# A change to a kernel

A Trainium2 kernel in Tile. Each change is traced through the code before it is run; then its result is given, and at the end why.

## The inputs

From the reference program:

~~~python
D_MODEL = 1024
BATCH = 1
SEQ = 256
DEPTH = 2
CHUNK = 64
PLE_DIM = 256
N_BRANCH = 4
LN_EPS = 1e-5
DEEPNORM_ALPHA = (2 * DEPTH) ** 0.25
DEEPNORM_BETA = (8 * DEPTH) ** -0.25
SB_HEADS = 4
SB_HEAD_DIM = 64
SB_BLOCK = 128
SB_W = SB_HEADS * SB_HEAD_DIM
SG_GROUPS = 4
SG_GROUP_DIM = 64
SG_CHUNK = 128
SG_W = SG_GROUPS * SG_GROUP_DIM
CA_HEADS = 4
CA_HEAD_DIM = 64
CA_LEFT_CHUNKS = 8
CA_BAND = (CA_LEFT_CHUNKS + 1) * CHUNK
CA_REL_MAX = 256
CA_REL_SIZE = (CHUNK - 1) + CA_REL_MAX + 1
CA_W = CA_HEADS * CA_HEAD_DIM
SSD_HEADS = 8
SSD_HEAD_DIM = 64
SSD_GROUPS = 2
SSD_HPG = SSD_HEADS // SSD_GROUPS
SSD_STATE = 64
SSD_CONV = 4
SSD_CHUNK = CHUNK
SSD_INNER = SSD_HEADS * SSD_HEAD_DIM
SSD_CONV_DIM = SSD_INNER + 2 * SSD_GROUPS * SSD_STATE
D_FF = 2816
N_EXPERTS = 8
TOP_K = 2
D_FF_EXPERT = 3584
N_DENSE = (DEPTH + 1) // 2
N_MOE = DEPTH // 2
COLS_A = 3 * SB_W
COLS_B = 2 * SG_W
COLS_C = 3 * CA_W
COLS_D = SSD_INNER + SSD_CONV_DIM + SSD_HEADS
~~~

The reference program's inputs, by name, type and shape:

~~~text
x: float32 [1, 256, 1024]
p: float32 [2, 1, 256, 256]
w_in: float32 [2, 1024, 7432]
w_br_a: float32 [2, 256, 1024]
w_br_b: float32 [2, 256, 1024]
w_br_c: float32 [2, 256, 1024]
w_br_d: float32 [2, 512, 1024]
w_out: float32 [2, 1024, 1024]
sg_ln_g: float32 [2, 256]
sg_ln_b: float32 [2, 256]
sg_w: float32 [2, 4, 128, 128]
sg_b: float32 [2, 4, 128]
ca_rel_bias: float32 [2, 4, 320]
ssd_conv_w: float32 [2, 4, 768]
ssd_conv_b: float32 [2, 768]
ssd_dt_bias: float32 [2, 8]
ssd_a_log: float32 [2, 8]
ssd_d: float32 [2, 8]
ssd_norm_g: float32 [2, 512]
ln1_g: float32 [2, 1024]
ln1_b: float32 [2, 1024]
ffn_w_gate: float32 [1, 1024, 2816]
ffn_w_up: float32 [1, 1024, 2816]
ffn_w_down: float32 [1, 2816, 1024]
moe_router: float32 [1, 1024, 8]
moe_w_gate: float32 [1, 8, 1024, 3584]
moe_w_up: float32 [1, 8, 1024, 3584]
moe_w_down: float32 [1, 8, 3584, 1024]
ple_w_gate: float32 [2, 1024, 1024]
ple_w_proj: float32 [2, 256, 1024]
ln2_g: float32 [2, 1024]
ln2_b: float32 [2, 1024]
~~~

## The kernel

This version passes the check below. Parts that the changes do not touch are left out, as marked.

~~~python
import math
from contextlib import ExitStack
import concourse.bass as bass
import concourse.tile as tile
from concourse import mybir
from concourse._compat import with_exitstack
from concourse.masks import make_identity
F32 = mybir.dt.float32
F32R = mybir.dt.float32r
I32 = mybir.dt.int32
AF = mybir.ActivationFunctionType
ALU = mybir.AluOpType
AX = mybir.AxisListType
PSUM = bass.MemoryType.PSUM
P = 128
D = 1024
KD = D // P
DEPTH = 2
SEQ = 256
TT = SEQ // P
HD = 64
FF = 2816
NE = 8
FE = 3584
FC = 512
NCH = FE // FC
ALPHA = (2 * DEPTH) ** 0.25
EPS = 1e-5
GC = math.sqrt(2.0 / math.pi)
GA = 0.044715
NEG = -1e30
BIG = 3e38
SET_ACT = "silu_and_others"
SET_EXP = "natural_log_exp_and_others"
C_CW, C_CB, C_DS, C_NG, C_DB, C_AL, NPRM = 0, 24, 30, 34, 38, 46, 54
UN = 1024
UW = 1056
RAW, MRAW, RING = 6, 8, 5
SK = 4
TAIL = 7
class Pair:
    def __init__(self, hi, lo):
        self.hi, self.lo = hi, lo
    def __getitem__(self, idx):
        return Pair(self.hi[idx], self.lo[idx])
    def view(self, pattern, **kw):
        return Pair(self.hi.rearrange(pattern, **kw), self.lo.rearrange(pattern, **kw))
class ActTables:
    def __init__(self, tc):
        self.tc, self.nc = tc, tc.nc
        self.pre, self.cur = None, []
    def _after(self, inst, name):
        self.tc.add_manual_dep(
            inst,
            name,
            mybir.DependencyInfo(mybir.DependencyClass.NoSync, mybir.DependencyReason.DATA),
            reason="activation table order",
        )
    def use(self, set_name):
        pre = self.nc.scalar.preload_act_table_set(set_name).ins
        for i in self.cur:
            self._after(pre, i.name)
        if self.pre is not None:
            self._after(pre, self.pre.name)
        self.pre, self.cur = pre, []
    def __call__(self, out, in_, func, **kw):
        i = self.nc.scalar.activation(out, in_, func, **kw).ins
        self._after(i, self.pre.name)
        self.cur.append(i)
@with_exitstack
def trunk_kernel(ctx: ExitStack, tc: tile.TileContext, a: dict, out: bass.AP, layers=DEPTH, tap=None):
    nc = tc.nc
    act = ActTables(tc)
    mm = nc.tensor.matmul
    const = ctx.enter_context(tc.tile_pool(name="const", bufs=1))
    ring = ctx.enter_context(tc.tile_pool(name="ring", bufs=1))
    base = ctx.enter_context(tc.tile_pool(name="base", bufs=2))
    psum = ctx.enter_context(tc.tile_pool(name="psum", bufs=4, space=PSUM))
    def pst(name):
        return psum.tile([P, 512], F32, tag="stream", name=name)
    def psa(name):
        return psum.tile([P, 512], F32, tag="acc", name=name)
    def split(src, hi, lo):
        nc.scalar.copy(hi, src)
        nc.vector.tensor_tensor(lo, src, hi.bitcast(F32), op=ALU.subtract)
    spare = []
    count = [0]
    def load(src, n=UN, keep=None):
        count[0] += 1
        if spare and count[0] % (RAW + MRAW) >= RAW:
            raw = spare[0].tile([P, UN], F32, tag="mraw", name="mraw", bufs=MRAW)
        else:
            raw = ring.tile([P, UW], F32, tag="raw", name="raw", bufs=RAW)
        nc.sync.dma_start(raw[:, :n], src)
        if keep is None:
            hi = ring.tile([P, UW], F32R, tag="hi", name="hi", bufs=RING)
            lo = ring.tile([P, UW], F32R, tag="lo", name="lo", bufs=RING)
        else:
            hi = keep.tile([P, UN], F32R, tag="khi", name="khi", bufs=SK)
            lo = keep.tile([P, UN], F32R, tag="klo", name="klo", bufs=SK)
        split(raw[:, :n], hi[:, :n], lo[:, :n])
        return Pair(hi[:, :n], lo[:, :n])
    def wmm(o, w, x, first, last):
        mm(o, w.hi, x.hi, start=first, stop=False, skip_group_check=True)
        mm(o, w.hi, x.lo, start=False, stop=False, skip_group_check=True)
        mm(o, w.lo, x.hi, start=False, stop=last, skip_group_check=True)
    def tmm(o, x, w, first, last):
        mm(o, x.hi, w.hi, start=first, stop=False, skip_group_check=True)
        mm(o, x.hi, w.lo, start=False, stop=False, skip_group_check=True)
        mm(o, x.lo, w.hi, start=False, stop=last, skip_group_check=True)
    def m1(o, l, r, first=True, last=True):
        mm(o, l, r, start=first, stop=last, skip_group_check=True)
    xT = Pair(
        base.tile([P, KD, SEQ], F32R, tag="xhi", name="xhi"),
        base.tile([P, KD, SEQ], F32R, tag="xlo", name="xlo"),
    )
    def load_xT(k0, n):
        raw = ring.tile([P, UW], F32, tag="raw", name="raw", bufs=RAW)
        nc.sync.dma_start(raw[:, : n * SEQ], a["xT"][:, k0 : k0 + n, :])
        r = raw[:, : n * SEQ].rearrange("p (k t) -> p k t", k=n)
        split(r, xT.hi[:, k0 : k0 + n, :], xT.lo[:, k0 : k0 + n, :])
    load_xT(0, 2)
    ident = const.tile([P, P], F32, name="ident")
    make_identity(nc, ident)
    tri = const.tile([P, 3, P], F32, name="tri")
    nc.gpsimd.memset(tri, 1.0)
    lim = const.tile([P, 3, P], F32, name="lim")
    nc.gpsimd.memset(lim, BIG)
    tris = const.tile([P, P], F32, name="tris")
    nc.gpsimd.memset(tris, 1.0)
    negtri = const.tile([P, P], F32, name="negtri")
    nc.gpsimd.memset(negtri, -1.0)
    negone = const.tile([P, P], F32, name="negone")
    nc.gpsimd.memset(negone, -1.0)
    one = const.tile([P, P], F32, name="one")
    nc.gpsimd.memset(one, 1.0)
    mean = const.tile([P, P], F32, name="mean")
    nc.gpsimd.memset(mean, 1.0 / 256.0)
    epst = const.tile([P, 1], F32, name="epst")
    nc.gpsimd.memset(epst, EPS)
    half = const.tile([P, 1], F32, name="half")
    nc.gpsimd.memset(half, -0.5)
    def sel(t, base_, cm, step, fill):
        nc.gpsimd.affine_select(
            t, t, pattern=[[step, P]], base=base_, channel_multiplier=cm, compare_op=ALU.is_ge, fill=fill
        )
    for j in (0, 2):
        sel(tri[:, j, :], 0, -1, 1, 0.0)
        sel(lim[:, j, :], -1, -1, 1, NEG)
    sel(tris, -1, -1, 1, 0.0)
    sel(negtri, 0, 1, -1, 0.0)
    lower = const.tile([P, NE, NE], F32, name="lower")
    nc.gpsimd.memset(lower, 1.0)
    nc.gpsimd.affine_select(
        lower, lower, pattern=[[1, NE], [-1, NE]], base=-1, channel_multiplier=0, compare_op=ALU.is_ge, fill=0.0
    )
    iota = const.tile([P, P], F32, name="iota")
    nc.gpsimd.iota(iota, pattern=[[1, P]], base=0, channel_multiplier=0, allow_small_or_imprecise_dtypes=True)
    tri0 = tri[:, 0, :]
    tri3 = tri.rearrange("p a b -> p (a b)")
    lim3 = lim.rearrange("p a b -> p (a b)")
    act.use(SET_ACT)
    x = const.tile([P, TT, D], F32, name="x")
    prm = const.tile([P, DEPTH, NPRM], F32, name="prm")
    def rsqrt_small(v, n, eps, pool):
        ve = pool.tile([P, n], F32, tag="rs0", name="rs0")
        r = pool.tile([P, n], F32, tag="rs1", name="rs1")
        q = pool.tile([P, n], F32, tag="rs2", name="rs2")
        g = nc.gpsimd
        g.tensor_scalar(ve, v, eps, None, op0=ALU.add)
        g.tensor_tensor(r, ve, half.to_broadcast([P, n]) if n > 1 else half, op=ALU.pow)
        g.tensor_tensor(q, r, r, op=ALU.mult)
        g.tensor_tensor(q, q, ve, op=ALU.mult)
        g.tensor_scalar(q, q, -0.5, 1.5, op0=ALU.mult, op1=ALU.add)
        g.tensor_tensor(r, r, q, op=ALU.mult)
        return r
    def layer_norm(res, dst, g, b, pool):
        st = pool.tile([P, 2, 6], F32, tag="lnst", name="lnst")
        for h in range(2):
            nc.vector.bn_stats(st[:, h, :], res[:, h * 512 : (h + 1) * 512])
        mv = pool.tile([P, 2], F32, tag="lnmv", name="lnmv")
        nc.vector.bn_aggr(mv, st)
        r = rsqrt_small(mv[:, 1:2], 1, EPS, pool)
        for h in range(2):
            s = slice(h * 512, (h + 1) * 512)
            nc.vector.scalar_tensor_tensor(
                dst[:, s], res[:, s], mv[:, 0:1], g[:, s], op0=ALU.subtract, op1=ALU.mult
            )
            nc.vector.scalar_tensor_tensor(dst[:, s], dst[:, s], r, b[:, s], op0=ALU.mult, op1=ALU.add)
    def transpose_split(src, t, dst):
        for h in range(2):
            ps = psa("xtp")
            for j in range(4):
                k = h * 4 + j
                nc.tensor.transpose(ps[:, j * P : (j + 1) * P], src[:, k * P : (k + 1) * P], ident)
            split(
                ps.rearrange("p (k t) -> p k t", k=4),
                dst.hi[:, h * 4 : h * 4 + 4, t * P : (t + 1) * P],
                dst.lo[:, h * 4 : h * 4 + 4, t * P : (t + 1) * P],
            )
    class Mixers:
        def __init__(self, l, wk, mix):
            self.l, self.wk, self.mix = l, wk, mix
            t = lambda shape, name: wk.tile(shape, F32, name=name, tag=name)
# ... lines 205 to 214 left out
            self.y = Pair(
                mix.tile([P, 10, SEQ], F32R, name="yhi", tag="yhi"),
                mix.tile([P, 10, SEQ], F32R, name="ylo", tag="ylo"),
            )
        def col(self, c):
            return self.prm[:, c : c + 1]
        def feat(self, unit, o, xT):
            w = load(a["w_feat"][self.l, unit]).view("p (k c) -> p k c", k=KD)
            for k in range(KD):
                wmm(o, w[:, k, :], xT[:, k, :], k == 0, k == KD - 1)
        def tok(self, items, hook=None):
            xT = self.xT
            ws = []
            for t in range(TT):
                for n, (src, cols, outs) in enumerate(items):
                    if t == 0:
                        ws.append([])
                    for u in range(2):
                        if t == 0:
                            ws[n].append(load(src[u], 4 * cols).view("p (k c) -> p k c", k=4))
                            if hook:
                                hook()
# ... lines 237 to 240 left out
        def project_tok(self, xT, hook):
# ... lines 242 to 251 left out
            for t in range(TT):
                nc.scalar.copy(self.vc[:, t, :], vc[t][:, :256])
                nc.vector.tensor_tensor(
                    self.dt[:, t, :], vc[t][:, 256:264], self.prm[:, C_DB : C_DB + 8], op=ALU.add
                )
            self.gelu2(vb, self.v.rearrange("p a b -> p (a b)"))
            self.tok([(a["w_va"][l], 256, [(va[:, 0:256], True), (va[:, 256:512], False)])])
            nc.scalar.copy(self.va.rearrange("p a b -> p (a b)"), va)
        def project_feat(self):
            l, xT = self.l, self.xT
            for i in range(6):
                ps = pst("pxbc")
                self.feat(i, ps[:, :SEQ], xT)
                self.conv(i, ps)
            for i in range(4):
                ps = pst("pz")
                self.feat(6 + i, ps[:, :SEQ], xT)
                act(self.sz[:, i, :], ps[:, :SEQ], AF.Silu)
            ps = pst("pu")
            for i in range(2):
                self.feat(10 + i, ps[:, i * SEQ : (i + 1) * SEQ], xT)
            self.gelu2(ps, self.u.rearrange("p a b -> p (a b)"))
        def pair_out(self, unit, dst, scale):
            ps = pst("pqk")
            for i in range(2):
                self.feat(unit + i, ps[:, i * SEQ : (i + 1) * SEQ], self.xT)
            nc.vector.tensor_scalar(dst.rearrange("p a b -> p (a b)"), ps, scale, None, op0=ALU.mult)
        def conv(self, i, ps):
            c = self.wk.tile([P, SEQ], F32, tag="cv", name="cv", bufs=2)
            nc.scalar.activation(
                c, ps[:, :SEQ], AF.Identity, bias=self.col(C_CB + i), scale=self.col(C_CW + 18 + i)
            )
            for j in range(3):
                s = 3 - j
                nc.vector.scalar_tensor_tensor(
                    c[:, s:], ps[:, : SEQ - s], self.col(C_CW + 6 * j + i), c[:, s:], op0=ALU.mult, op1=ALU.add
                )
            act(self.xbc[:, i, :], c, AF.Silu)
        def gelu2(self, ps, dst):
            s = self.wk.tile([P, 512], F32, tag="w512", name="w512", bufs=2)
            nc.scalar.activation(s, ps, AF.Square, scale=math.sqrt(GA))
            nc.vector.scalar_tensor_tensor(s, s, 1.0, ps, op0=ALU.add, op1=ALU.mult)
            act(s, s, AF.Tanh, scale=GC)
            nc.vector.scalar_tensor_tensor(dst, s, 1.0, ps, op0=ALU.add, op1=ALU.mult)
        def ssd_dt(self):
            wk = self.wk
            n = TT * 8
            dt = self.dt.rearrange("p a b -> p (a b)")
            w = lambda name: wk.tile([P, n], F32, tag=name, name=name)
            ab, e, s2, q = w("dta"), w("dte"), w("dts"), w("dtq")
            nc.vector.scalar_tensor_tensor(ab, dt, -1.0, dt, op0=ALU.mult, op1=ALU.max)
            act(e, ab, AF.Exp, scale=-1.0)
            nc.vector.tensor_scalar(ab, e, 2.0, None, op0=ALU.add)
            nc.vector.reciprocal(ab, ab)
            nc.vector.tensor_tensor(e, e, ab, op=ALU.mult)
            nc.vector.tensor_tensor(s2, e, e, op=ALU.mult)
            nc.vector.tensor_scalar(q, s2, 1.0 / 15.0, None, op0=ALU.mult)
            for m in (13, 11, 9, 7, 5, 3):
                nc.vector.scalar_tensor_tensor(q, q, 1.0 / m, s2, op0=ALU.add, op1=ALU.mult)
            nc.vector.scalar_tensor_tensor(q, q, 1.0, e, op0=ALU.add, op1=ALU.mult)
            nc.vector.tensor_scalar(dt, dt, 0.0, None, op0=ALU.max)
            nc.vector.scalar_tensor_tensor(dt, q, 2.0, dt, op0=ALU.mult, op1=ALU.add)
            ea = wk.tile([P, 8], F32, tag="ea", name="ea")
            act(ea, self.prm[:, C_AL : C_AL + 8], AF.Exp)
            self.da = wk.tile([P, TT, 8], F32, tag="da", name="da")
            for t in range(TT):
                nc.vector.scalar_tensor_tensor(
                    self.da[:, t, :], self.dt[:, t, :], -1.0, ea, op0=ALU.mult, op1=ALU.mult
                )
            ps = psa("pacs")
            m1(ps[:, 0:16], tri0, self.da.rearrange("p a b -> p (a b)"))
            m1(ps[:, 16:24], one, self.da[:, 0, :])
            self.acs = wk.tile([P, 24], F32, tag="acs", name="acs")
            nc.vector.tensor_copy(self.acs, ps[:, :24])
            self.off = wk.tile([P, 8], F32, tag="off", name="off")
            nc.vector.tensor_tensor(self.off, self.acs[:, 16:24], self.acs[:, 0:8], op=ALU.subtract)
            self.xdt = wk.tile([P, TT, 512], F32, tag="xdt", name="xdt")
            for t in range(TT):
                ps = psa("pxs")
                for i in range(4):
                    nc.tensor.transpose(
                        ps[:, i * P : (i + 1) * P], self.xbc[:, i, t * P : (t + 1) * P], ident
                    )
                nc.vector.tensor_tensor(
                    self.xdt[:, t, :].rearrange("p (h d) -> p h d", d=HD),
                    ps.rearrange("p (h d) -> p h d", d=HD),
                    self.dt[:, t, :].unsqueeze(2).to_broadcast([P, 8, HD]),
                    op=ALU.mult,
                )
            self.st = [wk.tile([P, 384], F32, tag="sp", name="st", bufs=2) for g in range(2)]
            for g in range(2):
                b = 64 * g
                bt, ct = self.xbc[b : b + 64, 4, :], self.xbc[b : b + 64, 5, :]
                ps = psa("pst")
                m1(ps[:, 0:256], bt[:, 0:P], ct, True, True)
                m1(ps[:, 256:384], bt[:, P:SEQ], ct[:, P:SEQ], False, True)
                nc.vector.tensor_tensor(self.st[g], ps[:, :384], tri3, op=ALU.mult)
        def ssd_pair(self, i):
            wk = self.wk
            ab = psa("pabc")
            for j in range(2):
                for t in range(TT):
                    h = 2 * i + j
                    m1(
                        ab[:, (2 * j + t) * P : (2 * j + t + 1) * P],
                        self.da[:, t, h : h + 1].to_broadcast([P, P]),
                        tri0,
                        j + t == 0,
                    )
            yp = psa("pyd")
            for j in range(2):
                h = 2 * i + j
                e = wk.tile([P, 384], F32, tag="e", name="e", bufs=2)
                for c, src, sc, op in (
                    (0, 2 * j, self.acs[:, h : h + 1], ALU.subtract),
                    (1, 2 * j + 1, self.off[:, h : h + 1], ALU.add),
                    (2, 2 * j + 1, self.acs[:, 8 + h : 9 + h], ALU.subtract),
                ):
                    nc.vector.tensor_scalar(
                        e[:, c * P : (c + 1) * P], ab[:, src * P : (src + 1) * P], sc, 0.0, op0=op, op1=ALU.min
                    )
                act(e, e, AF.Exp)
                nc.vector.tensor_tensor(e, e, self.st[h // 4], op=ALU.mult)
                b = 64 * j
                xd = self.xdt[:, :, h * HD : (h + 1) * HD]
                m1(yp[b : b + 64, 0:256], xd[:, 0, :], e[:, 0:256], True, False)
                m1(yp[b : b + 64, P:SEQ], xd[:, 1, :], e[:, 256:384], False, True)
            y = self.yd[:, i, :]
            nc.vector.scalar_tensor_tensor(
                y, self.xbc[:, i, :], self.col(C_DS + i), yp[:, :SEQ], op0=ALU.mult, op1=ALU.add
            )
            nc.vector.tensor_tensor(y, y, self.sz[:, i, :], op=ALU.mult)
        def ssd(self):
            wk = self.wk
            self.ssd_dt()
            self.yd = self.xbc[:, 0:4, :]
            ms = psa("pms")
            for i in range(4):
                self.ssd_pair(i)
                if i % 2 == 0:
                    sq = wk.tile([P, 2, SEQ], F32, tag="w512", name="sq", bufs=2)
                nc.scalar.activation(sq[:, i % 2, :], self.yd[:, i, :], AF.Square)
                if i % 2:
                    nc.vector.tensor_tensor(sq[:, 0, :], sq[:, 0, :], sq[:, 1, :], op=ALU.add)
                    m1(ms[:, (i // 2) * SEQ : (i // 2 + 1) * SEQ], mean, sq[:, 0, :], i == 1, True)
            r = wk.tile([P, 512], F32, tag="w512", name="w512", bufs=2)
            w = wk.tile([P, 512], F32, tag="w512", name="w512", bufs=2)
            act(w, ms, AF.Ln, bias=epst)
            act(r, w, AF.Exp, scale=-0.5)
            nc.vector.tensor_tensor(w, r, r, op=ALU.mult)
            nc.vector.scalar_tensor_tensor(w, ms, EPS, w, op0=ALU.add, op1=ALU.mult)
# ... lines 403 to 405 left out
                g = i // 2
                y = self.yd[:, i, :]
                nc.vector.scalar_tensor_tensor(
                    y, y, self.col(C_NG + i), r[:, g * SEQ : (g + 1) * SEQ], op0=ALU.mult, op1=ALU.mult
                )
            split(self.yd, self.y.hi[:, 6:10, :], self.y.lo[:, 6:10, :])
        def stick(self):
            wk = self.wk
            for i in range(2):
                yp = psa("pya")
                for j in range(2):
                    h, b = 2 * i + j, 64 * j
                    q, k = self.qa[b : b + 64, i, :], self.ka[b : b + 64, i, :]
                    z = psa("pza")
                    m1(z[:, 0:256], k[:, 0:P], q, True, False)
                    m1(z[:, 256:384], k[:, P:SEQ], q[:, P:SEQ], False, False)
                    z3 = z[:, :384]
                    sp = wk.tile([P, 3, P], F32, tag="sp", name="sp", bufs=2)
                    s = sp.rearrange("p a b -> p (a b)")
                    nc.scalar.activation(s, z3, AF.Abs)
                    act(s, s, AF.Exp, scale=-1.0)
                    act(s, s, AF.Ln, bias=1.0)
                    nc.vector.scalar_tensor_tensor(s, z3, 0.0, s, op0=ALU.max, op1=ALU.add)
                    nc.vector.tensor_tensor(
                        sp[:, 0:3:2, :], sp[:, 0:3:2, :], tris.unsqueeze(1).to_broadcast([P, 2, P]), op=ALU.mult
                    )
                    m1(z[:, 0:256], negtri, s[:, 0:256], False, False)
                    m1(z[:, P:SEQ], negone, s[:, 256:384], False, False)
                    m1(z[:, 256:384], negtri, s[:, 256:384], False, True)
                    e = wk.tile([P, 384], F32, tag="e", name="e", bufs=2)
                    nc.vector.tensor_tensor(e, z3, lim3, op=ALU.min)
                    act(e, e, AF.Exp)
                    v = self.va[:, :, h * HD : (h + 1) * HD]
                    m1(yp[b : b + 64, 0:256], v[:, 0, :], e[:, 0:256], True, False)
                    m1(yp[b : b + 64, P:SEQ], v[:, 1, :], e[:, 256:384], False, True)
                split(yp[:, :SEQ], self.y.hi[:, i, :], self.y.lo[:, i, :])
        def gating(self):
            wk = self.wk
            l = self.l
            nc.sync.dma_start(self.sgln, a["sgln"][l])
            nc.sync.dma_start(self.sgw, a["sgw"][l])
            sgb = wk.tile([P, 2, P], F32, tag="sgb", name="sgb")
            nc.sync.dma_start(sgb, a["sgb"][l])
            nc.vector.tensor_tensor(
                self.sgw, self.sgw, tri0.unsqueeze(1).to_broadcast([P, 4, P]), op=ALU.mult
            )
            mv = wk.tile([P, TT, 2], F32, tag="sgmv", name="sgmv")
            for t in range(TT):
                st = wk.tile([P, 6], F32, tag="sgst", name="sgst")
                nc.vector.bn_stats(st, self.v[:, t, :])
                nc.vector.bn_aggr(mv[:, t, :], st)
            r = rsqrt_small(mv[:, :, 1], TT, 4.0 * EPS, wk)
            for t in range(TT):
                v = self.v[:, t, :]
                nc.vector.scalar_tensor_tensor(
                    v, v, mv[:, t, 0:1], self.sgln[:, 0, :], op0=ALU.subtract, op1=ALU.mult
                )
                nc.vector.scalar_tensor_tensor(
                    v, v, r[:, t : t + 1], self.sgln[:, 1, :], op0=ALU.mult, op1=ALU.add
                )
            for i in range(2):
                ps = psa("pyb")
                for j in range(2):
                    g, b = 2 * i + j, 64 * j
                    for t in range(TT):
                        o = ps[b : b + 64, t * P : (t + 1) * P]
                        m1(o, self.v[:, t, g * 64 : (g + 1) * 64], self.sgw[:, g, :], t == 0, True)
                u = self.u[:, i, :]
                mx = wk.tile([P, SEQ], F32, tag="cv", name="mxd", bufs=2)
                nc.vector.tensor_tensor(
                    mx.rearrange("p (t s) -> p t s", t=TT),
                    ps[:, :SEQ].rearrange("p (t s) -> p t s", t=TT),
                    sgb[:, i, :].unsqueeze(1).to_broadcast([P, TT, P]),
                    op=ALU.add,
                )
                nc.vector.scalar_tensor_tensor(u, u, 0.5, mx, op0=ALU.mult, op1=ALU.mult)
                split(u, self.y.hi[:, 2 + i, :], self.y.lo[:, 2 + i, :])
        def band(self):
            wk = self.wk
            self.rel = wk.tile([P, 4, 256], F32, tag="xdt", name="rel")
            nc.sync.dma_start(self.rel, a["rel"][self.l])
            nc.vector.memset(self.rel[0:64, :, 192:256], NEG)
            for i in range(2):
                yp = psa("pyc")
                for j in range(2):
                    h, b = 2 * i + j, 64 * j
                    q, k = self.qc[b : b + 64, i, :], self.kc[b : b + 64, i, :]
                    ps = psa("psc")
                    m1(ps[:, 0:P], q[:, 0:P], k[:, 0:P], True, True)
                    m1(ps[:, P:384], q[:, P:SEQ], k, False, True)
                    s = wk.tile([P, 384], F32, tag="sp", name="sc", bufs=2)
                    m = wk.tile([P, 6], F32, tag="scm", name="scm", bufs=2)
                    for t, (lo, hi) in enumerate(((0, P), (P, 384))):
# ... lines 499 to 503 left out
                        )
                        act(
                            s[:, lo:hi], s[:, lo:hi], AF.Exp, bias=m[:, t : t + 1], accum_out=m[:, 2 + t : 3 + t]
                        )
                        nc.vector.reciprocal(m[:, 4 + t : 5 + t], m[:, 2 + t : 3 + t])
                        nc.vector.tensor_scalar(
                            s[:, lo:hi], s[:, lo:hi], m[:, 4 + t : 5 + t], None, op0=ALU.mult
                        )
                    tp = psa("ptp")
                    for c in range(3):
                        nc.tensor.transpose(tp[:, c * P : (c + 1) * P], s[:, c * P : (c + 1) * P], ident)
                    pt = wk.tile([P, 384], F32, tag="e", name="e", bufs=2)
                    nc.scalar.copy(pt, tp[:, :384])
                    v = self.vc[:, :, h * HD : (h + 1) * HD]
                    m1(yp[b : b + 64, 0:256], v[:, 0, :], pt[:, 0:256], True, False)
                    m1(yp[b : b + 64, P:SEQ], v[:, 1, :], pt[:, 256:384], False, True)
                split(yp[:, :SEQ], self.y.hi[:, 4 + i, :], self.y.lo[:, 4 + i, :])
    def gates(mx, f, xT, mix):
        t = mix.tile([P, 4, SEQ], F32, tag="t", name="t", bufs=5)
        for c in range(2):
            ps = pst("pg")
            for b in range(2):
                mx.feat(20 + 4 * f + 2 * c + b, ps[:, b * SEQ : (b + 1) * SEQ], xT)
            d = t[:, 2 * c : 2 * c + 2, :].rearrange("p a b -> p (a b)")
            if f < 4:
                nc.vector.tensor_copy(d, ps)
                act(d, d, AF.Tanh, scale=0.5)
            else:
                act(d, ps, AF.Tanh, scale=0.5)
        return t
    class Stream:
        def __init__(self, src):
            self.src, self.u, self.w = src, -1, None
        def get(self, i):
            if i // 8 != self.u:
                self.u = i // 8
                self.w = load(self.src[self.u])
            return self.w[:, (i % 8) * P : (i % 8 + 1) * P]
    def branches(mx, br, f, t, mg, mix):
        ps = [pst("pbr0"), pst("pbr1")]
        j = 0
        for b, n in enumerate((2, 2, 2, 4)):
            o = ps[b // 2][:, (b % 2) * SEQ : (b % 2 + 1) * SEQ]
# ... lines 547 to 562 left out
    def wide(acc, xs, w, t, first, last):
        for h in range(2):
            tmm(acc[t][h], xs, w[:, h * 512 : (h + 1) * 512], first, last)
    def accs(name, alloc=psa):
        return [[alloc(f"{name}{t}{h}") for h in range(2)] for t in range(TT)]
    def dense_ffn(l, x, xT, fp):
# ... lines 569 to 571 left out
        def down(f):
            wd[f] = load(a["ffn_down"][f], keep=fp if f >= nf - SK else None)
            if f < nf - TAIL:
                for t in range(TT):
                    wide(dacc, hs[f][:, t * P : (t + 1) * P], wd[f], t, f == 0, False)
        for f in range(nf):
# ... lines 578 to 584 left out
            g = fp.tile([P, SEQ], F32, tag="g", name="g", bufs=2)
            act(g, ps[0], AF.Silu)
            nc.vector.tensor_tensor(g, g, ps[1], op=ALU.mult)
            hs[f] = Pair(
                fp.tile([P, SEQ], F32R, tag="hhi", name="hhi", bufs=TAIL + 1),
                fp.tile([P, SEQ], F32R, tag="hlo", name="hlo", bufs=TAIL + 1),
# ... lines 591 to 601 left out
    class Route:
        def __init__(self, l, xT, fp):
            t = lambda name, shape=(P, TT, NE): fp.tile(list(shape), F32, name=name, tag=name)
            wr = Pair(fp.tile([P, KD, NE], F32R, name="wrhi"), fp.tile([P, KD, NE], F32R, name="wrlo"))
# ... lines 606 to 611 left out
            lT = fp.tile([NE, SEQ], F32, name="lT", tag="oh", bufs=2)
            nc.vector.tensor_copy(lT, ps[:NE, :SEQ])
            ps = psa("plg")
            for i in range(TT):
                nc.tensor.transpose(ps[:, i * NE : (i + 1) * NE], lT[:, i * P : (i + 1) * P], ident[:NE, :NE])
            lg = t("lg")
            nc.vector.tensor_copy(lg, ps[:, : TT * NE].rearrange("p (t e) -> p t e", t=TT))
            c = t("rc")
            four = (P, TT, NE, NE)
            gt, eq = t("gt", four), t("eq", four)
            lj = lg.unsqueeze(2).to_broadcast(list(four))
            le = lg.unsqueeze(3).to_broadcast(list(four))
            nc.vector.tensor_tensor(eq, lj, le, op=ALU.is_equal)
            nc.vector.tensor_tensor(gt, lj, le, op=ALU.is_gt)
            nc.vector.tensor_tensor(eq, eq, lower.unsqueeze(1).to_broadcast(list(four)), op=ALU.mult)
            nc.vector.tensor_tensor(gt, gt, eq, op=ALU.add)
            nc.vector.tensor_reduce(c, gt, axis=AX.X, op=ALU.add)
            self.sel, self.gate, self.rank = t("rsel"), t("rgate"), t("rrank")
            nc.vector.tensor_scalar(self.sel, c, 1.5, None, op0=ALU.is_lt)
            ps = psa("prk")
            m1(ps[:, 0:NE], tris, self.sel[:, 0, :], True, True)
            m1(ps[:, NE : 2 * NE], one, self.sel[:, 0, :], False, False)
            m1(ps[:, NE : 2 * NE], tris, self.sel[:, 1, :], False, True)
            m1(ps[:, 2 * NE : 3 * NE], one, self.sel[:, 0, :], False, False)
            m1(ps[:, 2 * NE : 3 * NE], one, self.sel[:, 1, :], False, True)
            nc.vector.tensor_copy(self.rank, ps[:, : 2 * NE].rearrange("p (t e) -> p t e", t=TT))
            self.lg, self.tot, self.fp = lg, ps, fp
        def gates(self):
            lg, fp = self.lg, self.fp
            most = fp.tile([P, 1], F32, name="most")
            nc.vector.tensor_reduce(most, self.tot[:, 2 * NE : 3 * NE], axis=AX.X, op=ALU.max)
            self.cnt = fp.tile([P, 1], I32, name="cnt")
            nc.vector.tensor_copy(self.cnt, most)
            m = fp.tile([P, TT], F32, name="rm")
            wide_m = m.unsqueeze(2).to_broadcast([P, TT, NE])
            nc.vector.tensor_reduce(m, lg, axis=AX.X, op=ALU.max)
            nc.vector.tensor_tensor(lg, lg, wide_m, op=ALU.subtract)
            act.use(SET_EXP)
            act(lg, lg, AF.Exp)
            act.use(SET_ACT)
            nc.vector.tensor_tensor(lg, lg, self.sel, op=ALU.mult)
            nc.vector.tensor_reduce(m, lg, axis=AX.X, op=ALU.add)
            nc.vector.reciprocal(m, m)
            nc.vector.tensor_tensor(self.gate, lg, wide_m, op=ALU.mult)
    def onehot(dst, rank, sel_):
        nc.vector.tensor_scalar(dst, iota, rank, sel_, op0=ALU.is_equal, op1=ALU.mult)
    def gather(oh, xt, n, dst):
        per = 512 // n
        for part, o in ((xt.hi, dst.hi), (xt.lo, dst.lo)):
            for k0 in range(0, KD, per):
                ps = psa("pga")
                for j in range(per):
                    k = k0 + j
                    for t in range(TT):
                        m1(
                            ps[:, j * n : (j + 1) * n],
                            part[:, t, k * P : (k + 1) * P],
# ... lines 669 to 674 left out
                if part is xt.hi:
                    nc.scalar.copy(d, p3)
                else:
                    nc.vector.tensor_copy(d, p3)
    class Expert:
        def __init__(self, wg, wu, wd, xg, fp):
            self.w, self.wd, self.xg, self.fp = (wg, wu), wd, xg, fp
            self.ps, self.h, self.hT = {}, None, None
            self.acc = None
        def proj(self, c, which):
            ps = pst("pe" + "gu"[which])
# ... lines 686 to 691 left out
            if which == 1:
                h = self.fp.tile([P, FC], F32, tag="g", name="eh", bufs=2)
                act(h, self.ps[0, c], AF.Silu)
                nc.vector.tensor_tensor(h, h, ps, op=ALU.mult)
                self.h = h
        def turn(self, c):
            h, ps = self.h, psa("pht")
            for j in range(FC // P):
                nc.tensor.transpose(ps[:, j * P : (j + 1) * P], h[:, j * P : (j + 1) * P], ident)
            self.hT = Pair(
                self.fp.tile([P, FC], F32R, tag="ethi", name="ethi", bufs=2),
                self.fp.tile([P, FC], F32R, tag="etlo", name="etlo", bufs=2),
            )
            split(ps, self.hT.hi, self.hT.lo)
# ... lines 706 to 719 left out
        def combine(self, oh, gate, x):
            y = Pair(
                self.fp.tile([P, D], F32R, tag="pp", name="eyhi", bufs=2),
                self.fp.tile([P, D], F32R, tag="pp", name="eylo", bufs=2),
            )
            ps = psa("poht")
            for t in range(TT):
                nc.tensor.transpose(ps[:, t * P : (t + 1) * P], oh[:, t, :].bitcast(F32), ident)
            ohT = self.fp.tile([P, SEQ], F32R, tag="ohT", name="ohT", bufs=2)
            nc.scalar.copy(ohT, ps[:, :SEQ])
            for h in range(2):
                s = slice(h * 512, (h + 1) * 512)
                split(self.acc[h], y.hi[:, s], y.lo[:, s])
            for t in range(TT):
                for h in range(2):
                    s = slice(h * 512, (h + 1) * 512)
                    ps = psa("pcb")
                    o = ohT[:, t * P : (t + 1) * P]
                    m1(ps, o, y.hi[:, s], True, False)
                    m1(ps, o, y.lo[:, s], False, True)
                    nc.vector.scalar_tensor_tensor(
                        x[:, t, s], ps, gate[:, t : t + 1], x[:, t, s], op0=ALU.mult, op1=ALU.add
                    )
    def moe(l, x, xt, fp, route, between):
        ohs, xgs = {}, {}
        def prepare(q):
            ohs[q] = fp.tile([P, TT, 2, P], F32R, tag="oh", name="oh", bufs=2)
            for t in range(TT):
                for j in range(2):
                    e = 2 * q + j
                    onehot(ohs[q][:, t, j, :], route.rank[:, t, e : e + 1], route.sel[:, t, e : e + 1])
            xgs[q] = Pair(
                base.tile([P, KD, SEQ], F32R, tag="xhi", name="xghi"),
                base.tile([P, KD, SEQ], F32R, tag="xlo", name="xglo"),
            )
            gather(ohs[q].rearrange("p t j s -> p t (j s)"), xt, 2 * P, xgs[q])
        def make(e):
            q, j = divmod(e, 2)
            return Expert(
                a["moe_gate"][e],
                a["moe_up"][e],
                a["moe_down"][e],
                xgs[q][:, :, j * P : (j + 1) * P],
                fp,
            )
# ... lines 765 to 770 left out
        for n, (e, c) in enumerate(steps):
            if c == NCH - 3 and e % 2 == 1 and e + 1 < NE:
                prepare(e // 2 + 1)
            if (e, c) == (0, 4):
                between()
            nxt = steps[n + 1] if n + 1 < len(steps) else None
            if nxt and nxt[1] == 0:
                ex[nxt[0]] = make(nxt[0])
# ... lines 779 to 786 left out
    def moe_rest(l, x, xt, fp, route):
        nc.vector.tensor_scalar(route.rank, route.rank, -float(P), None, op0=ALU.add)
        with tc.For_i(0, NE, 1) as e:
            oh = fp.tile([P, TT, P], F32R, tag="oh", name="oh2", bufs=2)
            for t in range(TT):
                onehot(oh[:, t, :], route.rank[:, t, 0:1], route.sel[:, t, 0:1])
            xg = Pair(
                base.tile([P, KD, P], F32R, tag="xhi", name="xghi"),
                base.tile([P, KD, P], F32R, tag="xlo", name="xglo"),
# ... lines 796 to 805 left out
            for v in (route.rank, route.sel, route.gate):
                s = fp.tile([P, TT, NE - 1], F32, tag="sh", name="sh")
                nc.vector.tensor_copy(s, v[:, :, 1:NE])
                nc.vector.tensor_copy(v[:, :, 0 : NE - 1], s)
    for l in range(layers):
        mixctx = ExitStack()
        mix = mixctx.enter_context(tc.tile_pool(name=f"mix{l}", bufs=1))
        with tc.tile_pool(name=f"wk{l}", bufs=1) as wk:
            mx = Mixers(l, wk, mix)
            rest = [2, 4, 6] if l == 0 else []
            def hook():
                while rest:
                    load_xT(rest.pop(0), 2)
                    if not rest:
                        nc.sync.dma_start(prm, a["prm"])
            mx.project_tok(xT, hook)
            mx.project_feat()
            praw = ring.tile([P, UW], F32, tag="raw", name="praw", bufs=RAW)
            nc.sync.dma_start(praw[:, :512], a["pT"][l].rearrange("p k t -> p (k t)"))
            pT = Pair(
                base.tile([P, 512], F32R, tag="phi", name="phi", bufs=1),
                base.tile([P, 512], F32R, tag="plo", name="plo", bufs=1),
            )
            split(praw[:, :512], pT.hi, pT.lo)
            pT = pT.view("p (k t) -> p k t", k=2)
            act.use(SET_EXP)
            mx.ssd()
            mx.pair_out(12, mx.qa, 0.125)
# ... lines 834 to 838 left out
            mx.gating()
            act.use(SET_ACT)
            if l == 0:
                nc.sync.dma_start(x, a["x"].rearrange("(a p) d -> p a d", p=P))
                nc.vector.tensor_scalar(x, x, ALPHA, None, op0=ALU.mult)
            if tap:
                tap("y", l, mx.y)
            ts = [gates(mx, f, xT, mix) for f in range(4)]
            br = Stream(a["w_br"][l])
            mg = Pair(
                base.tile([P, KD, SEQ], F32R, tag="xhi", name="mhi"),
                base.tile([P, KD, SEQ], F32R, tag="xlo", name="mlo"),
# ... lines 851 to 853 left out
            def proj_out(k):
                wo[k] = load(a["w_out"][l, k])
                if k < KD - SK:
                    for t in range(TT):
                        wide(acc, mg[:, k, t * P : (t + 1) * P], wo[k], t, k == 0, False)
# ... lines 859 to 871 left out
        with tc.tile_pool(name=f"ff{l}", bufs=1) as fp:
# ... lines 873 to 877 left out
            pp = [
                fp.tile([P, TT, 512], F32, tag="pp", name="pp", bufs=2),
                fp.tile([P, TT, 512], F32, tag="pp1", name="pp1"),
            ]
            for t in range(TT):
                for h in range(2):
                    nc.scalar.activation(pp[h][:, t, :], pacc[t][h], AF.Identity, scale=0.5)
            def norm_rows(n):
                r = fp.tile([P, 2, D], F32, tag="lng", name="lng")
                nc.sync.dma_start(r, a["lnp"][l, n : n + 2].rearrange("n p d -> p n d"))
                return r
            lng = norm_rows(0)
            xT = Pair(
                base.tile([P, KD, SEQ], F32R, tag="xhi", name="xhi"),
                base.tile([P, KD, SEQ], F32R, tag="xlo", name="xlo"),
# ... lines 893 to 899 left out
            def gated(h, fresh, apart):
                us, os = [], [pst("pgt0"), pst("pgt1")]
                def unit(t, u):
                    for j in range(2):
                        k = 2 * u + j
                        tmm(os[t], xT[:, k, t * P : (t + 1) * P], us[u][:, j, :], k == 0, k == KD - 1)
# ... lines 906 to 913 left out
                for t in range(TT):
                    g = fp.tile([P, 512], F32, tag="g", name="pg", bufs=2)
                    act(g, os[t], AF.Tanh, scale=0.5)
                    p = pp[h][:, t, :]
                    xs = x[:, t, h * 512 : (h + 1) * 512]
# ... lines 919 to 925 left out
            if l % 2:
                route = Route(l, xT, fp)
                xt = Pair(
                    fp.tile([P, TT, D], F32R, name="xthi"), fp.tile([P, TT, D], F32R, name="xtlo")
# ... lines 930 to 935 left out
            else:
                nc.vector.tensor_scalar(x[:, :, 512:], x[:, :, 512:], ALPHA, None, op0=ALU.mult)
            if tap:
                tap("x1", l, x)
            if l % 2 == 0:
                dense_ffn(l, x, xT, fp)
            else:
                with tc.tile_pool(name="mraw", bufs=1) as mraw:
# ... lines 944 to 946 left out
            if l + 1 < layers:
                xT = Pair(
                    base.tile([P, KD, SEQ], F32R, tag="xhi", name="xhi"),
                    base.tile([P, KD, SEQ], F32R, tag="xlo", name="xlo"),
                )
            def finish():
                for t in range(TT):
                    if l + 1 == layers:
                        xo = fp.tile([P, D], F32, tag="pp", name="xo", bufs=2)
                        layer_norm(x[:, t, :], xo, lng[:, 0, :], lng[:, 1, :], fp)
                        nc.sync.dma_start(out[t * P : (t + 1) * P, :], xo)
                    else:
                        layer_norm(x[:, t, :], x[:, t, :], lng[:, 0, :], lng[:, 1, :], fp)
                        transpose_split(x[:, t, :], t, xT)
            finish()
            if l + 1 < layers:
                nc.vector.tensor_scalar(x, x, ALPHA, None, op0=ALU.mult)
            elif l % 2:
                cnt = nc.values_load(route.cnt[0:1, 0:1], min_val=0, max_val=SEQ)
# ... lines 966 to 968 left out
def lay_out(np, i):
    f = {k: np.asarray(v) for k, v in i.items()}
    c = np.ascontiguousarray
    L = DEPTH
# ... lines 973 to 977 left out
    def units(m, cols):
        t = m.reshape(*m.shape[:-2], KD, P, m.shape[-1])
        return np.stack(
            [t[..., s : s + P].swapaxes(-3, -2).reshape(*m.shape[:-2], P, KD * P) for s in cols], axis=-3
        )
# ... lines 983 to 990 left out
    def halves(m):
        n = m.shape[-1]
        return c(m.reshape(L, 2, 4, P, n).transpose(0, 1, 3, 2, 4).reshape(L, 2, P, 4 * n))
# ... lines 994 to 1012 left out
    def tiles(v):
        return v.reshape(L, -1, P).transpose(0, 2, 1)
    rows = lambda v: np.broadcast_to(v[:, None, :], (L, P, v.shape[-1]))
    a["prm"] = c(
        np.concatenate(
# ... lines 1018 to 1030 left out
    a["sgb"] = c(np.repeat(f["sg_b"], 64, axis=1).reshape(L, 2, P, P).transpose(0, 2, 1, 3))
    q = np.arange(P)[:, None]
    k = np.arange(P)[None, :]
    idx = np.concatenate([np.clip(P + q - k, -63, 256), np.clip(q - k, -63, 256)], axis=1) + 63
    a["rel"] = c(f["ca_rel_bias"][:, :, idx].transpose(0, 2, 1, 3))
    a["lnp"] = c(np.stack([rows(f[n]) for n in ("ln1_g", "ln1_b", "ln2_g", "ln2_b")], axis=1))
    return a
def kernel(**inputs):
# ... lines 1039 to 1043 left out
    aps = {
        n: nc.dram_tensor(f"in_{n}", v.shape, mybir.dt.from_np(v.dtype), kind="ExternalInput").ap()
        for n, v in arrays.items()
    }
    out = nc.dram_tensor("out_0_dram", (SEQ, D), F32, kind="ExternalOutput").ap()
# ... lines 1049 to 1053 left out
~~~

## The check

Each version is built for the chip and then run in the instruction-level simulator with its race detector on. The run must end, and the outputs must be finite and agree with the reference within bounds. A version can fail by a data race, a semaphore race, a deadlock, NaN or inf, wrong values, a read of memory that it has not written, or a refusal by the build. The simulator fills memory that was never written with NaN and refuses most reads of bytes that still belong to an earlier tile. Tile gives a tile its slot at its first write; tiles of one tag take their slots in the order in which the code first writes them, while other ready work may be reordered; a deadlock over slots is found when the kernel is built.

## Change 1, to the kernel above

~~~diff
--- before.py
+++ after.py
@@ -29,7 +29,6 @@
 GC = math.sqrt(2.0 / math.pi)
 GA = 0.044715
 NEG = -1e30
-BIG = 3e38
 SET_ACT = "silu_and_others"
 SET_EXP = "natural_log_exp_and_others"
 C_CW, C_CB, C_DS, C_NG, C_DB, C_AL, NPRM = 0, 24, 30, 34, 38, 46, 54
@@ -124,8 +123,8 @@
     make_identity(nc, ident)
     tri = const.tile([P, 3, P], F32, name="tri")
     nc.gpsimd.memset(tri, 1.0)
-    lim = const.tile([P, 3, P], F32, name="lim")
-    nc.gpsimd.memset(lim, BIG)
+    mask = const.tile([P, 3, P], F32R, name="mask")
+    nc.gpsimd.memset(mask.bitcast(F32), 0.0)
     tris = const.tile([P, P], F32, name="tris")
     nc.gpsimd.memset(tris, 1.0)
     negtri = const.tile([P, P], F32, name="negtri")
@@ -146,7 +145,7 @@
         )
     for j in (0, 2):
         sel(tri[:, j, :], 0, -1, 1, 0.0)
-        sel(lim[:, j, :], -1, -1, 1, NEG)
+        sel(mask[:, j, :], -1, -1, 1, NEG)
     sel(tris, -1, -1, 1, 0.0)
     sel(negtri, 0, 1, -1, 0.0)
     lower = const.tile([P, NE, NE], F32, name="lower")
@@ -158,7 +157,9 @@
     nc.gpsimd.iota(iota, pattern=[[1, P]], base=0, channel_multiplier=0, allow_small_or_imprecise_dtypes=True)
     tri0 = tri[:, 0, :]
     tri3 = tri.rearrange("p a b -> p (a b)")
-    lim3 = lim.rearrange("p a b -> p (a b)")
+    mask3 = mask.rearrange("p a b -> p (a b)")
+    identr = const.tile([P, P], F32R, name="identr")
+    nc.scalar.copy(identr, ident)
     act.use(SET_ACT)
     x = const.tile([P, TT, D], F32, name="x")
     prm = const.tile([P, DEPTH, NPRM], F32, name="prm")
@@ -275,7 +276,7 @@
             ps = pst("pqk")
             for i in range(2):
                 self.feat(unit + i, ps[:, i * SEQ : (i + 1) * SEQ], self.xT)
-            nc.vector.tensor_scalar(dst.rearrange("p a b -> p (a b)"), ps, scale, None, op0=ALU.mult)
+            nc.scalar.activation(dst.rearrange("p a b -> p (a b)"), ps, AF.Identity, scale=scale)
         def conv(self, i, ps):
             c = self.wk.tile([P, SEQ], F32, tag="cv", name="cv", bufs=2)
             nc.scalar.activation(
@@ -321,10 +322,10 @@
             ps = psa("pacs")
             m1(ps[:, 0:16], tri0, self.da.rearrange("p a b -> p (a b)"))
             m1(ps[:, 16:24], one, self.da[:, 0, :])
-            self.acs = wk.tile([P, 24], F32, tag="acs", name="acs")
-            nc.vector.tensor_copy(self.acs, ps[:, :24])
+            self.nacs = wk.tile([P, 16], F32, tag="nacs", name="nacs")
+            nc.vector.tensor_scalar(self.nacs, ps[:, :16], -1.0, None, op0=ALU.mult)
             self.off = wk.tile([P, 8], F32, tag="off", name="off")
-            nc.vector.tensor_tensor(self.off, self.acs[:, 16:24], self.acs[:, 0:8], op=ALU.subtract)
+            nc.vector.tensor_tensor(self.off, ps[:, 16:24], self.nacs[:, 0:8], op=ALU.add)
             self.xdt = wk.tile([P, TT, 512], F32, tag="xdt", name="xdt")
             for t in range(TT):
                 ps = psa("pxs")
@@ -362,16 +363,13 @@
             for j in range(2):
                 h = 2 * i + j
                 e = wk.tile([P, 384], F32, tag="e", name="e", bufs=2)
-                for c, src, sc, op in (
-                    (0, 2 * j, self.acs[:, h : h + 1], ALU.subtract),
-                    (1, 2 * j + 1, self.off[:, h : h + 1], ALU.add),
-                    (2, 2 * j + 1, self.acs[:, 8 + h : 9 + h], ALU.subtract),
+                for c, src, bias in (
+                    (0, 2 * j, self.nacs[:, h : h + 1]),
+                    (1, 2 * j + 1, self.off[:, h : h + 1]),
+                    (2, 2 * j + 1, self.nacs[:, 8 + h : 9 + h]),
                 ):
-                    nc.vector.tensor_scalar(
-                        e[:, c * P : (c + 1) * P], ab[:, src * P : (src + 1) * P], sc, 0.0, op0=op, op1=ALU.min
-                    )
-                act(e, e, AF.Exp)
-                nc.vector.tensor_tensor(e, e, self.st[h // 4], op=ALU.mult)
+                    act(e[:, c * P : (c + 1) * P], ab[:, src * P : (src + 1) * P], AF.Exp, bias=bias)
+                nc.vector.scalar_tensor_tensor(e, e, 1.0, self.st[h // 4], op0=ALU.min, op1=ALU.mult)
                 b = 64 * j
                 xd = self.xdt[:, :, h * HD : (h + 1) * HD]
                 m1(yp[b : b + 64, 0:256], xd[:, 0, :], e[:, 0:256], True, False)
@@ -420,21 +418,17 @@
                     m1(z[:, 0:256], k[:, 0:P], q, True, False)
                     m1(z[:, 256:384], k[:, P:SEQ], q[:, P:SEQ], False, False)
                     z3 = z[:, :384]
-                    sp = wk.tile([P, 3, P], F32, tag="sp", name="sp", bufs=2)
-                    s = sp.rearrange("p a b -> p (a b)")
+                    m1(z3, identr, mask3, False, False)
+                    s = wk.tile([P, 384], F32, tag="sp", name="sp", bufs=2)
                     nc.scalar.activation(s, z3, AF.Abs)
                     act(s, s, AF.Exp, scale=-1.0)
                     act(s, s, AF.Ln, bias=1.0)
                     nc.vector.scalar_tensor_tensor(s, z3, 0.0, s, op0=ALU.max, op1=ALU.add)
-                    nc.vector.tensor_tensor(
-                        sp[:, 0:3:2, :], sp[:, 0:3:2, :], tris.unsqueeze(1).to_broadcast([P, 2, P]), op=ALU.mult
-                    )
                     m1(z[:, 0:256], negtri, s[:, 0:256], False, False)
                     m1(z[:, P:SEQ], negone, s[:, 256:384], False, False)
                     m1(z[:, 256:384], negtri, s[:, 256:384], False, True)
                     e = wk.tile([P, 384], F32, tag="e", name="e", bufs=2)
-                    nc.vector.tensor_tensor(e, z3, lim3, op=ALU.min)
-                    act(e, e, AF.Exp)
+                    act(e, z3, AF.Exp)
                     v = self.va[:, :, h * HD : (h + 1) * HD]
                     m1(yp[b : b + 64, 0:256], v[:, 0, :], e[:, 0:256], True, False)
                     m1(yp[b : b + 64, P:SEQ], v[:, 1, :], e[:, 256:384], False, True)
@@ -526,7 +520,7 @@
                 mx.feat(20 + 4 * f + 2 * c + b, ps[:, b * SEQ : (b + 1) * SEQ], xT)
             d = t[:, 2 * c : 2 * c + 2, :].rearrange("p a b -> p (a b)")
             if f < 4:
-                nc.vector.tensor_copy(d, ps)
+                nc.scalar.copy(d, ps)
                 act(d, d, AF.Tanh, scale=0.5)
             else:
                 act(d, ps, AF.Tanh, scale=0.5)
~~~

### Trace

1. The diff in order.
   - `BIG` is removed.
   - `lim` (F32) becomes `mask` (F32R, [128,3,128]), zeroed through a bitcast, and the `sel` loop for j = 0 and 2 now writes `mask`.
   - `lim3` becomes `mask3`, and a new `identr` (F32R, [128,128]) is written by a scalar copy.
   - `pair_out` moves its PSUM evacuation from vector to `nc.scalar.activation(... AF.Identity, scale=scale)`.
   - `ssd_dt`: `acs` [P,24] becomes `nacs` [P,16], negated, and `off` now reads PSUM.
   - `ssd_pair`: three clamped subtractions and one Exp become three biased Exps, then `min 1.0` and a multiply.
   - `stick`: one more matmul into `z`; the `tris` multiply and the `lim3` clamp go.
   - `gates`: `tensor_copy` becomes `nc.scalar.copy`.

2. Names. `BIG` was used only for `lim`, and `lim3` only in `stick`; both uses are gone. `tris` is still used in `Route`. All printed readers of `self.acs` (the `off` line and three in `ssd_pair`) are rewritten. Lines 403 to 405 are left out; they sit after the pairs, in the normalisation. No stale name remains in the printed lines.

3. `mask` contents. `sel(t, -1, -1, 1, NEG)` keeps an element where -1 - p + q >= 0, that is q > p, and otherwise writes -1e30. At p=0, q=0 is masked and q=1 kept; at p=127 every q is masked. Block j=1 keeps the zeros of the memset. All 384 columns are written before the matmul, by `memset(mask.bitcast(F32), 0.0)` and then `affine_select`. The bitcast names the same tile, so Tile orders the writes. No unwritten bytes.

4. Does the build accept these F32R writers? `identr` is written by a scalar copy into F32R, the form `split` uses for `hi`. Blocks 0 and 2 have an F32R output from `affine_select`. Block 1 is written only as F32, with 0.0, whose bits are the same under any rounding. A check that every producer of an F32R operand declares F32R would object to the memset; the Trainium skill does not say such a check exists. This stays as a residual build risk.

5. PSUM accumulation in `z`. `m1(z[:, 0:256], ..., True, False)` clears the bank's bits on four quadrants and sets columns 0 to 255. `m1(z[:, 256:384], ..., False, False)` finds clear bits and overwrites. `m1(z3, identr, mask3, False, False)` then finds all 384 set and adds. The Trainium skill's PSUM page gives exactly this rule: without `first_mm`, add where the bit is set, overwrite where clear. Output is 128 partitions by 384 columns, 1536 bytes, within one 2 KiB bank. Matmuls complete in program order.

6. Could the mask produce NaN? Each product is 1.0 times a mask entry or 0 times a finite one, so nothing but the entry is added. At a masked element z is about -1e30: Abs gives 1e30, Exp of -1e30 gives 0, Ln(1+0) gives 0, max(z,0) gives 0, so s = 0. That equals the old multiply by `tris`. Unmasked elements receive +0, and block 1 is untouched, as before.

7. The later matmuls `negtri`, `negone`, `negtri` add finite sums to z. A masked element stays near -1e30 and `act(e, z3, AF.Exp)` gives 0, as the old clamp did. An unmasked one is z minus softplus terms that include its own, hence not positive apart from rounding. Tile serialises the Abs and max reads against the adjoining TensorE writes to the bank. Equivalent.

8. `ssd_dt`. The multiply reads `ps[:, :16]` with -1.0, giving -acs for both tiles. `off` = `ps[:, 16:24]` + `nacs[:, 0:8]` = total - acs0, the old value. One tensor input is in PSUM and one in SBUF, as the PSUM page requires of VectorE.

9. `ssd_pair`, i=0, j=0, h=0: c=0 reads ab block 0 with bias `nacs[:,0]`; c=1 reads block 1 with `off[:,0]`; c=2 reads block 1 with `nacs[:,8]`. At i=1, j=1, h=3: blocks 2, 3, 3 and biases 3, 3, 11. Last, i=3, j=1, h=7: biases 7, 7, 15, and 15 is the last of 16 columns. All 384 columns of `e` are written before the vector read. min(exp(x),1) equals exp(min(x,0)).

10. Can Exp overflow now? In diagonal blocks below causality x = acs[t]-acs[s] is positive, up to the summed |da| over 128 steps. Past about 88 the result is +inf. `min 1.0` turns inf into 1.0 before the multiply by `st`, which is 0 there, so no inf × 0 is formed. The off-diagonal block has x <= 0. The remaining exposure is a check that objects to inf inside `e`; the size of x depends on input data not printed.

11. Activation tables. Identity and Copy run outside `act`, but the Trainium skill's ScalarE page places copy and identity in every set. The three Exps go through `act` after `act.use(SET_EXP)`. `scalar.copy(identr, ident)` precedes `act.use(SET_ACT)`, as the first `split` does.

12. `gates`: the copy writes `d`, then Tanh reads and overwrites it on the same engine; Tile supplies the RAW wait. The `pg` slot is released by the ScalarE copy, which depends on no later tile. `pair_out` likewise. No slot cycle arises; `z`, `sp` and `e` keep their tag counts.

13. Space, mixer phase, in bytes: ring 67584; base 36864; const about 15544; mix 40960; wk about 48900 with `__init__` partly inferred. Sum about 209850, plus 512 for `identr`, less 32 for `nacs`: about 210330, below about 208 KiB. The MoE phase with `mraw` 32768 comes to roughly 210600, plus 512 to about 211100. Both fit by over 1.5 KiB, although left-out allocations make these estimates.

14. Weighing. No certain fault was found. The riskiest new access is the matmul reading `mask3`; its bytes are closed by the memset and `sel` lines, its addition by the set bits of step 5. Possible failures are a build refusal over F32R producers or space, then an intermediate inf in `e`. The forecast is a pass.

Verdict before the run: it passes the check (chance of passing: 70 in 100).

### Result

The version produced NaN or inf.

~~~text
NonfiniteError: dt.float32@pabc_872_set+256:[[512, 128], [1, 128]]_acted has 610 nonfinite elements, 3.72314453125%
~~~

## Trying a fix

Step 10 found this fault. Offset `+256` with 128 columns of `pabc` is block 2: j=1, c=0, a diagonal block, where acausal x overflows Exp. The 610 elements (3.72% of 16384) fail before `min 1.0`. Block c=2 has the same slip; both need clamping before Exp.

~~~diff
--- before.py
+++ after.py
@@ -369,5 +369,10 @@
                     (2, 2 * j + 1, self.nacs[:, 8 + h : 9 + h]),
                 ):
-                    act(e[:, c * P : (c + 1) * P], ab[:, src * P : (src + 1) * P], AF.Exp, bias=bias)
+                    ec, ac = e[:, c * P : (c + 1) * P], ab[:, src * P : (src + 1) * P]
+                    if c == 1:
+                        act(ec, ac, AF.Exp, bias=bias)
+                    else:
+                        nc.vector.tensor_scalar(ec, ac, bias, 0.0, op0=ALU.add, op1=ALU.min)
+                        act(ec, ec, AF.Exp)
                 nc.vector.scalar_tensor_tensor(e, e, 1.0, self.st[h // 4], op0=ALU.min, op1=ALU.mult)
                 b = 64 * j
~~~

Both diagonal Exps now receive at most 0, so they cannot overflow. Block c=1 keeps its biased Exp, since its sum of non-positive steps stays at or below 0 apart from rounding. No tile, tag or byte is added, and Tile orders the vector write before the Exp. The remaining risk is a second fault in `stick`, where -1e30 now enters `z`; its values stay finite by the arithmetic of steps 5 to 7. Chance of passing: 85 in 100.

The patched version passed the check.

The pass confirms that clamping blocks c = 0 and c = 2 before Exp removes the inf, and that c = 1 may keep its biased Exp on these inputs; the patched version was not run on a chip. It removes the inf that the check rejects. By the code's arithmetic the unpatched version forms the same products after `min 1.0` and the multiply by `st`, so the patch quiets the check and does not mend a wrong output. It gives up the change's single ScalarE step for two of the three blocks, which wait for VectorE again. The later `op0=ALU.min` now matters for c = 1 alone.

## Why change 1 failed

The deciding rule is in the check: a version fails for NaN or inf, and the message shows that an intermediate result counts. Before the change, `0.0, op0=op, op1=ALU.min` bounded every exponent ahead of Exp.

By the code's arithmetic, min(inf, 1.0) is 1.0 and `st` is 0 below the diagonal, so likely only the checker objects. Not run on a chip.

The trace in hindsight. Step 10 reached the place and drew the wrong conclusion from a true statement: "`min 1.0` turns inf into 1.0 before the multiply". It treated the later clamp as sufficient and left "a check that objects to inf inside `e`" as a side risk, though the check lists NaN or inf among its failures. The removed `op1=ALU.min` ahead of Exp was the printed warning that positive exponents had been bounded there. The input values are not printed, but nothing in the printed code bounds the summed `da`, so a pass could not rest on it. Step 14 then ranked this below builder doubts that the run did not bear out.

Step 1 speaks of three clamped subtractions in `ssd_pair`; they were two subtractions and, at c = 1, an `ALU.add`. Step 2 miscounts: `ssd_pair` read `self.acs` twice, at c = 0 and c = 2; c = 1 reads `self.off`. In step 10 the longest difference spans 127 steps, not 128. Step 4's F32R doubt did not stop the build: the simulator ran, and the patched version passed with those lines unchanged.

To carry over. When a clamp moves from an Exp's input to its output, check whether any element, later masked or not, can overflow in between, because this check rejects inf in an intermediate result even when a later `min` removes it.
